# A change to a kernel

A Trainium2 kernel in raw Bass. Each change is traced through the code before it is run; then its result is given, and at the end why.

## The inputs

From the reference program:

~~~python
D_MODEL = 1024
BATCH = 1
SEQ = 128
DEPTH = 2
DEC_BATCH = 1
DEC_SEQ = 256
PAST_LEN = 128
GRID_W = 64
N_Q_HEADS = 8
N_KV_HEADS = 2
GQA_GROUP = N_Q_HEADS // N_KV_HEADS
HEAD_DIM = 64
AXIS_DIM = HEAD_DIM // 2
ATTN_WIDTH = N_Q_HEADS * HEAD_DIM
KV_WIDTH = N_KV_HEADS * HEAD_DIM
ROPE_THETA = 10000.0
Q_BLOCK = 128
HGRN_HEADS = 4
HGRN_K = 128
HGRN_V = 128
HGRN_WIDTH = HGRN_HEADS * HGRN_K
HGRN_CHUNK = 64
N_EXPERTS = 16
N_GROUPS = 4
EXPERTS_PER_GROUP = N_EXPERTS // N_GROUPS
TOP_K = 2
D_FF = 512
EPS = 1e-6
IN_WIDTHS = (ATTN_WIDTH, KV_WIDTH, KV_WIDTH, HGRN_WIDTH, HGRN_WIDTH, HGRN_WIDTH, HGRN_WIDTH, HGRN_WIDTH, D_MODEL, D_MODEL)
IN_COLS = ATTN_WIDTH + 2 * KV_WIDTH + 5 * HGRN_WIDTH + 2 * D_MODEL
kernel_name = 'hybrid_gqa_hgrn2_moe_diffusion_step'
F32 = jnp.float32
_drawn_inputs = setup_inputs
def setup_inputs(seed: int = 0) -> dict:
    key = jax.random.key(seed)
    ks = jax.random.split(key, 32)
    def nrm(k, shape, scale=1.0):
        return jax.random.normal(k, shape, F32) * scale
    return {
        'x_prompt': nrm(ks[0], (BATCH, SEQ, D_MODEL)),
        'x_sample': nrm(ks[1], (DEC_BATCH, DEC_SEQ, D_MODEL)),
        'cache_k': nrm(ks[2], (DEC_BATCH, DEPTH, N_KV_HEADS, PAST_LEN, HEAD_DIM)),
        'cache_v': nrm(ks[3], (DEC_BATCH, DEPTH, N_KV_HEADS, PAST_LEN, HEAD_DIM)),
        'state_fwd': nrm(ks[4], (DEC_BATCH, DEPTH, HGRN_HEADS, HGRN_K, HGRN_V), 0.5),
        'state_bwd': nrm(ks[5], (DEC_BATCH, DEPTH, HGRN_HEADS, HGRN_K, HGRN_V), 0.5),
        'c': nrm(ks[6], (DEC_BATCH, D_MODEL)),
        'c_ctx': nrm(ks[7], (D_MODEL,)),
        'norm1_w': 1.0 + nrm(ks[8], (DEPTH, D_MODEL), 0.02),
        'norm2_w': 1.0 + nrm(ks[9], (DEPTH, D_MODEL), 0.02),
        'w_mod': nrm(ks[10], (DEPTH, D_MODEL, 6 * D_MODEL), 0.5 * D_MODEL ** -0.5),
        'b_mod': nrm(ks[11], (DEPTH, 6 * D_MODEL), 0.02),
        'w_in': nrm(ks[12], (DEPTH, D_MODEL, IN_COLS), D_MODEL ** -0.5),
        'q_norm_w': 1.0 + nrm(ks[13], (DEPTH, HEAD_DIM), 0.02),
        'k_norm_w': 1.0 + nrm(ks[14], (DEPTH, HEAD_DIM), 0.02),
        'hgrn_lb_fwd': 1.0 + nrm(ks[15], (DEPTH, HGRN_WIDTH), 0.1),
        'hgrn_lb_bwd': 1.0 + nrm(ks[16], (DEPTH, HGRN_WIDTH), 0.1),
        'hgrn_norm_w': 1.0 + nrm(ks[17], (DEPTH, HGRN_V), 0.02),
        'w_br_attn': nrm(ks[18], (DEPTH, ATTN_WIDTH, D_MODEL), ATTN_WIDTH ** -0.5),
        'w_br_hgrn': nrm(ks[19], (DEPTH, HGRN_WIDTH, D_MODEL), HGRN_WIDTH ** -0.5),
        'w_out': nrm(ks[20], (DEPTH, D_MODEL, D_MODEL), D_MODEL ** -0.5),
        'w_router': nrm(ks[21], (D_MODEL, N_EXPERTS), D_MODEL ** -0.5),
        'b_router': nrm(ks[22], (N_EXPERTS,), 0.01),
        'w_exp_gate': nrm(ks[23], (DEPTH, N_EXPERTS, D_MODEL, D_FF), D_MODEL ** -0.5),
        'w_exp_up': nrm(ks[24], (DEPTH, N_EXPERTS, D_MODEL, D_FF), D_MODEL ** -0.5),
        'w_exp_down': nrm(ks[25], (DEPTH, N_EXPERTS, D_FF, D_MODEL), D_FF ** -0.5),
    }
def setup_inputs(seed=0):
    import zlib
    import numpy as np
    out = dict(_drawn_inputs(seed))
    spreads = {}
    factors = {'cache_k': 3.142,
     'state_fwd': 8.0,
     'state_bwd': 8.0,
     'norm1_w': 2.798,
     'q_norm_w': 8.0,
     'k_norm_w': 2.86,
     'hgrn_norm_w': 4.239}
    for name, (base, spread) in spreads.items():
        noise = np.random.default_rng([zlib.crc32(name.encode()), seed]).standard_normal(out[name].shape)
        drawn = base * np.exp(spread * noise) if base else spread * noise
        out[name] = __import__('jax').numpy.asarray(drawn.astype(out[name].dtype))
    for name, factor in factors.items():
        out[name] = (out[name] * factor).astype(out[name].dtype)
    return out
~~~

## The kernel

This version passes the check below. Parts that the changes do not touch are left out, as marked.

~~~python
from contextlib import ExitStack
import numpy as np
import concourse.bass as bass
from concourse import mybir
F32 = mybir.dt.float32
I32 = mybir.dt.int32
U8 = mybir.dt.uint8
ALU = mybir.AluOpType
ACT = mybir.ActivationFunctionType
AX = mybir.AxisListType
P = 128
D = 1024
KC = D // P
NT = 3
TOK = NT * P
DEPTH = 2
# ... lines 17 to 26 left out
YROWS = (NE + MAX_EXTRA) * BLK
XROWS = YROWS + BLK
FAR = 10000.0
NLOAD = NE - 2
XS = [len(range(s, NE, 3)) for s in (3, 4, 2)]
IDLE_TURN = 1
YS = [(NE + 1 - b) // 3 for b in range(3)]
MODS = 12
# ... lines 35 to 46 stand in the diff
    return (units + [("ga", 0)] + lev[:4] + [("ga", 1)] + lev[4:]
            + [("wba", 0), ("gh", 0), ("gh", 1), ("wbh", 0), ("wo", 0), ("wo", 1)])
MIX_UNITS = [mix_units(L) for L in range(DEPTH)]
MIX_SLOTS = 4
NU = [len(u) for u in MIX_UNITS]
UNIT_NO = [{u: n for n, u in enumerate(units)} for units in MIX_UNITS]
LAST_GROUP = {"q": NT - 1, "kv": NT - 1, "hq": HH - 1, "ff": HH - 1, "fb": HH - 1, "i": NT - 1, "g": NT - 1,
              "wba": KC - 1, "wbh": KC - 1}
def last_group(unit):
    kind, i = unit
    if kind == "mod":
        return unit
    if kind in ("ga", "gh"):
        return kind, 4 * i + 3
    return kind, 2 * (NT - 1) + i if kind == "wo" else LAST_GROUP[kind]
COL0 = {("q", 0): 0, ("kv", 0): 512, ("hq", 0): 768, ("ff", 0): 1280, ("fb", 0): 1792, ("i", 0): 2304,
        ("g", 0): 2816, ("ga", 0): 3328, ("ga", 1): 3840, ("gh", 0): 4352, ("gh", 1): 4864}
def mod_groups(first, last):
    return [("mod", m) for m in range(first, last)]
# ... lines 66 to 73 stand in the diff
    for j in range(KC):
        m = MOD_LEV * (L + 1) + j
        gs += [("ga", j)] + (after(m - 1) if j > 0 else []) + [("mod", m)]
    return (gs + after(m) + [("wba", j) for j in range(KC)] + [(k, j) for j in range(KC) for k in ("gh", "wbh")]
            + [("wo", n) for n in range(2 * NT)])
GROUPS = [groups(L) for L in range(DEPTH)]
ALL_GROUPS = [(L, g) for L in range(DEPTH) for g in GROUPS[L]]
GROUP_NO = {lg: n for n, lg in enumerate(ALL_GROUPS)}
def unit_slots(L):
    slots, held = [], [0] * MIX_SLOTS
    for n, u in enumerate(MIX_UNITS[L]):
        s = (n if L == 0 else (n + 3) % MIX_SLOTS) if n < MIX_SLOTS else held.index(min(held))
# ... lines 86 to 88 left out
UNIT_SLOT = [unit_slots(L)[0] for L in range(DEPTH)]
SLOT_LOADS = [[UNIT_SLOT[L].count(s) for s in range(9)] for L in range(DEPTH)]
EXPERT_LOADS = [6] * 2 + [5] * 7
FIRST_EXPERTS = [[4, 5] + sorted(range(MIX_SLOTS), key=lambda s: unit_slots(L)[1][s]) for L in range(DEPTH)]
# ... lines 93 to 95 left out
ATT_AT = {g: k for k, g in enumerate([("hq", 3)] + [("ff", h) for h in range(HH)] + [("fb", h) for h in range(HH)]
# ... lines 97 to 138 left out
def build(nc, a, o):
    y_prompt, y_sample, new_k, new_v, new_sf, new_sb = o
    mod_scr = nc.dram_tensor("mod_scr", [DEPTH, MODS, 2, 512], F32, kind="Internal").ap()
# ... lines 142 to 144 left out
    with ExitStack() as ctx:
        def sb(name, shape, dt=F32):
            return ctx.enter_context(nc.sbuf_tensor(name, shape, dt))
        def sem(name):
            return ctx.enter_context(nc.semaphore(name))
# ... lines 150 to 153 left out
        modb = sb("modb", [P, 3, 2, D])
        hrow = rows_nw[:, 0:NT * D].rearrange("p (t c) -> p t c", t=NT)
        nw = rows_nw[:, NT * D:(NT + 1) * D]
        hT = hT_gen[:, 0:KC * TOK].rearrange("p (k t) -> p k t", k=KC)
# ... lines 158 to 160 left out
        nwT = sb("nwT", [P, DEPTH, KC])
        modT = sb("modT", [P, DEPTH, 2, KC, 2])
        lbT = sb("lbT", [P, DEPTH, 2, HH])
        omT = sb("omT", [P, DEPTH, 2, HH])
        lbe = sb("lbe", [P, 4, 8])
        qnw = sb("qnw", [P, DEPTH, HD])
        knw = sb("knw", [P, DEPTH, HD])
        hnw = sb("hnw", [P, DEPTH, HK])
        cst = sb("cst", [P, KC, 2, 16])
        brow = sb("brow", [P, DEPTH, P])
# ... lines 171 to 173 left out
        mbias = sb("mbias", [P, DEPTH, 8, 8])
# ... lines 175 to 187 left out
        S = ring[:, 4:6, :].rearrange("p a b -> p (a b)")
        Q = S[:, 0:1536].rearrange("p (t c) -> p t c", t=NT)
        sg = Q
        Kd = S[:, 1536:2560].rearrange("p (b g u d) -> p b g u d", b=4, g=NKV, u=2)
        Vt = S[:, 2560:3072].rearrange("p (b c) -> p b c", b=4)
        qTa = S[:, 3072:4608].rearrange("p (r t) -> p r t", r=4)
        kT = S[:, 4608:5632].rearrange("p (g k) -> p g k", g=NKV)
        prob = S[:, 5632:7168].rearrange("p (b u k) -> p b u k", b=2, u=2)
        PT = S[:, 7168:7936].rearrange("p (u k) -> p u k", u=2)
        AT = S[:, 1536:3072].rearrange("p (s t) -> p s t", s=SEG)
        E = [S[:, 3072:4608], S[:, 4608:6144]]
        orow = E[1].rearrange("p (t c) -> p t c", t=NT)
        MB = modb[:, 0:2].rearrange("p a b c -> p (a b c)")
        attnT = MB[:, 0:1536].rearrange("p (r t) -> p r t", r=4)
        W = [S[:, 6144:7680], MB[:, 1536:3072]]
# ... lines 203 to 216 left out
        gs = gen[:, 2560:3328].rearrange("p (b t) -> p b t", b=2)
# ... lines 218 to 243 left out
        sc, sel, rank, top, oh0, oh1, selm, pos, t48, idxa = [ysb[0][:, NT * NE * i:NT * NE * (i + 1)] for i in range(10)]
        cmp1, cmp2 = gsil[:, 0:192], actb[:, 0:192]
        gsum, grank, gb = gs_(12), gs_(12), gs_(12)
        cnt, novf, ovs, ob = gs_(16), gs_(16), gs_(16), gs_(16)
        idxf, wsum, wrec, wlast = gs_(6), gs_(NT), gs_(NT), gs_(NT)
        assert off[0] <= 7192
        spare = (modb[:, 2].rearrange("p a b -> p (a b)"), gen[:, 7192:9240])
        results = S[:, 0:2 * NT * D].rearrange("p (t c d) -> p t c d", t=NT, c=2)
# ... lines 252 to 257 stand in the diff
        pS = ctx.enter_context(nc.psum_tensor("pS", [P, 2, 512], F32))
# ... lines 259 to 264 stand in the diff
        prow_silu = sem("prow_silu")
        prow_T = sem("prow_T")
        cst_ready = sem("cst_ready")
        lb_ready = sem("lb_ready")
        small_in = sem("small_in")
        x_in = sem("x_in")
        zeroed = sem("zeroed")
        layer_in = sem("layer_in")
# ... lines 273 to 275 left out
        mod_evac = sem("mod_evac")
# ... lines 277 to 279 left out
        mc_evac = sem("mc_evac")
# ... lines 281 to 288 left out
        hT_v = sem("hT_v")
        hT_a = sem("hT_a")
        group = sem("group")
# ... lines 292 to 408 left out
            return w[:, :].rearrange("p (k n) -> p k n", k=k)
        def gate_and_up(e):
            sg, su, _ = slots_of(e)
            wg = [rows_of(weights[sg], KC)[:, k, :] for k in range(KC)] if sg < 9 else \
                [rows_of(x, 4)[:, k, :] for x in spare for k in range(4)]
            return wg, [rows_of(weights[su], KC)[:, k, :] for k in range(KC)]
        def down_of(e):
            return rows_of(weights[slots_of(e)[2]], 4)
# ... lines 417 to 423 stand in the diff
            "hq": lambda L, i: (hgq_ready, HH * L + i + 1),
            "ff": lambda L, i: (f_sig, 2 * HH * L + i + 1),
            "fb": lambda L, i: (f_sig, 2 * HH * L + HH + i + 1),
            "i": lambda L, i: (vrow_ready, NT * L + i + 1),
            "g": lambda L, i: (sg_mul, NT * L + i + 1),
            "ga": lambda L, i: (ga_ready, KC * L + i + 1),
            "wba": lambda L, i: (wba_done, KC * L + i + 1),
            "gh": lambda L, i: (gh_ready, KC * L + i + 1),
            "wbh": lambda L, i: (wbh_done, KC * L + i + 1),
            "wo": lambda L, i: (wo_evac, 2 * NT * L + i + 1),
        }
# ... lines 435 to 441 stand in the diff
            return ap.unsqueeze(axis).broadcast_to(shape)
        @block.sync
        def _(sp):
            sp.dma_start(prow[0:8, :], a["c_ctx"].rearrange("(k c) -> k c", k=8)).then_inc(setup_in, 16)
            sp.dma_start(prow[8:16, :], a["c"].rearrange("b (k c) -> (b k) c", k=8)).then_inc(setup_in, 16)
            for d, n in enumerate(("hgrn_lb_fwd", "hgrn_lb_bwd")):
                sp.dma_start(prow[16 + 8 * d:24 + 8 * d, :],
# ... lines 449 to 453 left out
            def unit(L, name):
# ... lines 455 to 457 left out
                if kind == "mod":
                    c0 = 512 * (i % MODS)
                    src = a["w_mod"][i // MODS].rearrange("(k p) n -> p k n", p=P)[:, :, c0:c0 + 512]
                elif kind == "wba" or kind == "wbh":
                    dst = ring[:, s, :].rearrange("p (k n) -> p k n", k=4)
                    src = a["w_br_attn" if kind == "wba" else "w_br_hgrn"][L].rearrange("(k p) n -> p k n", p=P)
                elif kind == "wo":
                    src = a["w_out"][L].rearrange("(k p) n -> p k n", p=P)[:, :, 512 * i:512 * (i + 1)]
                else:
                    width = 256 if kind == "kv" else 512
                    c0 = COL0[name]
                    dst = dst[:, :, 0:width]
                    src = a["w_in"][L].rearrange("(k p) n -> p k n", p=P)[:, :, c0:c0 + width]
                sp.dma_start(dst, src).then_inc(landed[s], 16)
            def expert(L, e, s, part):
# ... lines 473 to 477 left out
                    dst = weights[s].rearrange("p (a m) -> p a m", a=2)
                return sp.dma_start(dst, src).then_inc(landed[s], 16)
            def token_rows(row, dst, s):
                sp.dma_start(dst, x_scr[row * BLK:(row + 1) * BLK, :].rearrange("r (h c) -> (r h) c", h=2)).then_inc(s, 16)
            def count_further(e):
                sp.reg_add(ov, ov, sp.value_load(nov[0:1, bass.ds(e, 1)], min_val=0, max_val=5))
            def further_done(e, gate_and_up=False):
# ... lines 485 to 498 stand in the diff
                    elif L > 0:
                        if n == 0:
                            sp.wait_ge(e_down, L * NE - 2)
                            further_done(NE - 3)
                            sp.wait_ge(yg_in[0], 32 * L)
                        if n == 1:
                            sp.wait_ge(e_down, L * NE)
# ... lines 506 to 509 left out
                    if (L, name) == (0, ("ff", 0)):
# ... lines 511 to 521 left out
                for slot in FIRST_EXPERTS[L]:
                    if slot < MIX_SLOTS:
                        last = max(n for n in range(NU[L]) if UNIT_SLOT[L][n] == slot)
                        sp.wait_ge(group, gno(L, last_group(MIX_UNITS[L][last])) + 1)
                    elif slot == MIX_SLOTS:
# ... lines 527 to 582 left out
                for hf in range(2):
                    sp.dma_start(weights[s][:, 2048 * hf:2048 * (hf + 1)], src[:, hf, :]
                                 ).then_inc((down_half, landed[s])[hf], 16)
                sp.wait_ge(mod_stored, 16 * (L + 1))
                for cnd in range(2):
                    sp.dma_start(modb[:, 2, cnd, :].rearrange("p (a n) -> p a n", a=2),
                                 bc(mod_scr[L, 10:12, cnd, :], [P, 2, 512], 0)).then_inc(gate2_in, 16)
            sp.wait_ge(x_done, NT * (DEPTH - 1) + 1)
            sp.dma_start(y_prompt[0], xs[:, 0, :]).then_inc(out_done, 16)
            for t in range(1, NT):
                sp.wait_ge(x_done, NT * (DEPTH - 1) + t + 1)
                sp.dma_start(y_sample[0, (t - 1) * P:t * P, :], xs[:, t, :]).then_inc(out_done, 16)
            sp.wait_ge(out_done, 16 * NT)
            sp.wait_ge(st_stored, 16 * 2 * DEPTH)
            sp.wait_ge(kv_stored, 16 * 2 * DEPTH)
        @block.gpsimd
        def _(pool):
# ... lines 600 to 606 left out
            def load_mod(L, v, dst, s):
                for cnd in range(2):
                    src = bc(mod_scr[L, 2 * v:2 * v + 2, cnd, :], [P, 2, 512], 0)
                    pool.dma_start(modb[:, dst, cnd, :].rearrange("p (a n) -> p a n", a=2), src).then_inc(s, 16)
# ... lines 611 to 615 left out
            for L in range(DEPTH):
                pool.dma_start(brow[0:6 * D // P, L, :], a["b_mod"][L].rearrange("(r c) -> r c", c=P)).then_inc(layer_in, 16)
            for L in range(DEPTH):
                for t in range(NT):
                    mean_root(ms_done, 2 * NT * L + t + 1, t, 1, rstd_done)
                if L == 0:
                    pool.wait_ge(landed[3], 16)
                    for n, (dst, name, w) in enumerate(((qnw, "q_norm_w", HD), (knw, "k_norm_w", HD), (hnw, "hgrn_norm_w", HK))):
                        for l in range(DEPTH):
# ... lines 625 to 627 left out
                    for l in range(DEPTH):
                        for cnd in range(2):
                            pool.dma_start(mbias[64 * cnd:64 * (cnd + 1), l, :, :],
                                           a["b_mod"][l, 512 * MOD_FIRST:512 * MODS].rearrange("(u j i) -> j u i", j=64, i=8)
# ... lines 632 to 642 left out
                for n in range(2 * NT):
                    isq, t = n < NT, n % NT
                    heads = NQ if isq else NKV
# ... lines 646 to 649 left out
                    x = Q[:, t, :].rearrange("p (h d) -> p h d", h=NQ) if isq else Kd[:, t, :, 0, :]
                    w = (qnw if isq else knw)[:, L, :]
# ... lines 652 to 667 left out
                    if not isq:
# ... lines 669 to 700 left out
                pool.wait_ge(group, gno(L, ("wba", KC - 1)) + 1)
# ... lines 702 to 710 left out
                pool.tensor_scalar(nw.rearrange("p (k c) -> p c k", k=KC),
                                   modb[:, 0, 1, :].rearrange("p (c k) -> p c k", k=KC), 1.0, None, ALU.mult
# ... lines 713 to 723 left out
                pool.wait_ge(landed[0], landed_e(L, 0, NE // 3))
# ... lines 725 to 730 left out
        def _(act):
            def sync_group(L, name):
                act.wait_ge(group, gno(L, name) + 1)
                return bank[gno(L, name) % 2]
            act.sem_inc(e_silu, 1)
            act.sem_inc(e_y, 1)
            act.sem_inc(xo_got, 1)
            act.sem_inc(e_ydma[2], 1)
            act.wait_ge(setup_in, 16 * 6)
# ... lines 740 to 746 stand in the diff
            further_l = act.alloc_register("act_further_layer")
# ... lines 748 to 756 stand in the diff
                b = m % 2
                act.wait_ge(mod_evac, m + 1)
                act.wait_ge(part_in[b], 16 * rows_before(m, b))
                act.dma_start(part_scr[b].rearrange("q c n -> (q c) n"),
                              modb[0:P:16, 2, 0, 512 * b:512 * (b + 1)]).then_inc(part_out[b], 16)
            def parts_load(m):
                b = m % 2
                act.wait_ge(part_out[b], 16 * (rows_before(m, b) + 1))
                act.wait_ge(mod_summed, ROW_MODS.index(m) // 8)
                act.dma_start(mparts[:, ROW_MODS.index(m) % 8, :, :],
                              part_scr[b].rearrange("q c (j i) -> (c j) q i", i=8)).then_inc(part_in[b], 16)
            def rows_store(L):
                act.wait_ge(mod_summed, L + 1)
                act.dma_start(mod_scr[L, MOD_FIRST:MODS].rearrange("u c (j i) -> (c j) u i", i=8),
# ... lines 771 to 780 left out
            def mods_behind(L, kind):
                if L == 0 and kind in MOD_BEHIND:
                    m = MOD_BEHIND[kind]
                    mod_copy(L, m)
                    mod_copy(L, m + 1)
                    parts_store(m)
                    parts_store(m + 1)
            def hT_half(n, t):
                act.wait_ge(hT_made, 2 * NT * n + 2 * t + 2)
                act.copy(hT[:, 4:8, t * P:(t + 1) * P],
                         bank[3 + 2 * t].rearrange("p (k t) -> p k t", k=4)).then_inc(hT_a, 1)
# ... lines 792 to 798 left out
            def norm1_out(L, t):
                cnd = min(t, 1)
                act.wait_ge(hT_made, 2 * NT * 2 * L + 2 * t + 2)
                act.wait_ge(mc_evac, MOD_FIRST * (L + 1))
                for k in range(4, KC):
                    ins = act.activation(hT[:, k, t * P:(t + 1) * P], bank[3 + 2 * t][:, P * (k - 4):P * (k - 3)],
                                         ACT.Identity, bias=modT[:, L, 0, k, cnd:cnd + 1],
                                         scale=modT[:, L, 1, k, cnd:cnd + 1])
                ins.then_inc(hT_a, 1)
# ... lines 808 to 820 left out
            def att(L, k):
                if k < ATT_STEPS:
                    nk = P if k % NT == 0 else 3 * P
                    c0 = 80 + 8 * (k % 2)
# ... lines 825 to 827 left out
                    for u in range(2):
                        act.activation(prob[:, k % 2, u, 0:nk], bank[2 + u][:, 0:nk], ACT.Exp,
                                       bias=stat[:, c0 + 2 + u:c0 + 3 + u], scale=float(HD) ** -0.5,
                                       accum_out=stat[:, c0 + 4 + u:c0 + 5 + u]).then_inc(at_exp, 1)
# ... lines 832 to 834 left out
                    if k >= 2:
                        act.wait_ge(at_out, ATT_STEPS * L + k - 1)
                    act.copy(PT[:, 1, 0:nk], bank[5][:, 0:nk]).then_inc(at_PTa, 1)
            def lev(L, s):
                if s < LEV_STEPS:
                    for side in range(2):
                        act.wait_ge(lv_D, 2 * (NLEV * L + s - 1) + side + 1)
                        x = LR[s % 2][side]
# ... lines 843 to 853 stand in the diff
                    norm1_out(L, 0)
                    norm1_square(L, 1)
                    norm1_square(L, 2)
                for t in range(min(L, 1), NT):
                    norm1_out(L, t)
                for h in range(HH - 1):
                    sync_group(L, ("hq", h))
                    act.activation(qh[:, h * TOK:(h + 1) * TOK], bank[gno(L, ("hq", h)) % 2][:, 0:TOK],
# ... lines 862 to 870 left out
                ps = sync_group(L, ("hq", HH - 1))
                act.activation(qh[:, (HH - 1) * TOK:HH * TOK], ps[:, 0:TOK], ACT.Sigmoid).then_inc(sig_done, 1)
                att(L, 0)
                mods_behind(L, "hq")
                if L > 0:
                    act.wait_ge(st_stored, 16 * 2 * L)
                for d, kind in enumerate(("ff", "fb")):
                    for h in range(HH):
                        ps = sync_group(L, (kind, h))
# ... lines 880 to 882 left out
                        if d == 0 and h == 1:
                            rows_behind(L, "hq", parts_load)
# ... lines 885 to 891 left out
                for t in range(NT):
                    ps = sync_group(L, ("i", t))
                    act.copy(v_rows[:, t, :], ps).then_inc(vrow_ready, 1)
                    att(L, ATT_AT[("i", t)])
                    if t == 1:
                        rows_behind(L, "fb", parts_load)
                mods_behind(L, "i")
                for t in range(NT):
                    ps = sync_group(L, ("g", t))
# ... lines 901 to 903 left out
                for j in range(KC):
                    ps = sync_group(L, ("ga", j))
# ... lines 906 to 915 left out
                    mod_copy(L, m)
# ... lines 917 to 936 left out
                for j in range(KC):
                    ps = sync_group(L, ("gh", j))
                    if j >= 2:
                        act.wait_ge(merged, KC * L + j - 1)
                    act.activation(gs[:, j % 2, :], ps[:, 0:TOK], ACT.Sigmoid).then_inc(gh_ready, 1)
# ... lines 942 to 1010 left out
        def _(dve):
# ... lines 1012 to 1016 left out
            def sync_group(L, name):
                dve.wait_ge(group, gno(L, name) + 1)
                return bank[gno(L, name) % 2]
# ... lines 1020 to 1033 left out
            lr = lraw[:, :].rearrange("p (d l h) -> p l d h", d=2, l=DEPTH)
            lb4 = lbe[:, :, :].rearrange("p n (d h) -> p n d h", d=2)
            link(dve.tensor_tensor(lb4[:, 0], lr[:, 0], lr[:, 1], ALU.max))
            for l in range(DEPTH):
# ... lines 1038 to 1049 left out
            def norm_scale(L):
                dve.wait_ge(mods_in, 16 * 4 * (L + 1))
                dve.wait_ge(nw_in, 16 * (L + 1))
                for cnd in range(2):
                    ins = dve.scalar_tensor_tensor(modb[:, 1, cnd, :], modb[:, 1, cnd, :], 1.0, nw[:, :],
                                                   ALU.add, ALU.mult)
                link(ins)
            def hT_half(n, t):
                dve.wait_ge(hT_made, 2 * NT * n + 2 * t + 1)
                dve.tensor_copy(hT[:, 0:4, t * P:(t + 1) * P],
                                bank[2 + 2 * t].rearrange("p (k t) -> p k t", k=4)).then_inc(hT_v, 1)
            def mod_cols(m):
                l, v, k0 = m // MODS, m % MODS // 2, 4 * (m % 2)
                ps = sync_group(0, ("mc", m))[:, 0:8].rearrange("p (k c) -> p k c", c=2)
                dst = modT[:, l, v, k0:k0 + 4, :]
                if v == 0:
                    ins = dve.tensor_copy(dst, ps)
                else:
                    ins = dve.scalar_tensor_tensor(dst, ps, 1.0, bc(nwT[:, l, k0:k0 + 4], [P, 4, 2], 2),
                                                   ALU.add, ALU.mult)
                ins.then_inc(mc_evac, 1)
# ... lines 1071 to 1083 left out
            def norm1_out(L, t):
                cnd = min(t, 1)
                dve.wait_ge(hT_made, 2 * NT * 2 * L + 2 * t + 1)
                for k in range(4):
                    ins = dve.tensor_scalar(hT[:, k, t * P:(t + 1) * P],
                                            bank[2 + 2 * t][:, P * k:P * (k + 1)],
                                            modT[:, L, 1, k, cnd:cnd + 1], modT[:, L, 0, k, cnd:cnd + 1],
                                            ALU.mult, ALU.add)
                ins.then_inc(hT_v, 1)
            def gated(L, t, hf):
# ... lines 1094 to 1096 left out
                link(dve.tensor_tensor(y_gated[:, half], bank[2 + 2 * t + hf], modb[:, 2, min(t, 1), half], ALU.mult))
# ... lines 1098 to 1110 left out
            def last_scaled(L, hf):
                t, c = NT - 1, slice(64 * hf, 64 * hf + 64)
                h = hrow[:, t, :].rearrange("p (k c) -> p c k", k=KC)
                x, scale = (v.rearrange("p (c k) -> p c k", k=KC) for v in (xs[:, t, :], modb[:, 1, 1, :]))
                dve.tensor_tensor(h[:, c, :], x[:, c, :], scale[:, c, :], ALU.mult).then_inc(u_ready, 1)
            def norm2(L, t):
# ... lines 1117 to 1119 left out
                x, scale, shift = (v.rearrange("p (c k) -> p c k", k=KC)
                                   for v in (xs[:, t, :], modb[:, 1, min(t, 1), :], modb[:, 0, min(t, 1), :]))
                link(dve.scalar_tensor_tensor(h, x, stat[:, t:t + 1], scale, ALU.mult, ALU.mult))
                dve.tensor_tensor(h, h, shift, ALU.add).then_inc(h_ready, 1)
            def att(L, k):
                if k < ATT_STEPS:
                    nk = P if k % NT == 0 else 3 * P
                    c0 = 80 + 8 * (k % 2)
                    dve.wait_ge(at_scores, ATT_STEPS * L + k + 1)
                    link(dve.tensor_reduce(stat[:, c0:c0 + 2], pS[:, :, 0:nk], AX.X, ALU.max))
                    dve.tensor_scalar(stat[:, c0 + 2:c0 + 4], stat[:, c0:c0 + 2], -float(HD) ** -0.5, None,
                                      ALU.mult).then_inc(at_max, 1)
                    dve.wait_ge(at_exp, 2 * (ATT_STEPS * L + k + 1))
                    link(dve.reciprocal(stat[:, c0 + 6:c0 + 8], stat[:, c0 + 4:c0 + 6]))
                    for u in range(2):
                        x = prob[:, k % 2, u, 0:nk]
                        ins = dve.tensor_scalar(x, x, stat[:, c0 + 6 + u:c0 + 7 + u], None, ALU.mult)
# ... lines 1137 to 1147 left out
            def lev(L, s):
# ... lines 1149 to 1152 left out
                elif s < LEV_STEPS:
# ... lines 1154 to 1172 left out
            def wba(L, j):
                ps = sync_group(L, ("wba", j))
                dve.wait_ge(ga_ready, KC * (L + 1))
                dve.tensor_tensor(mergedT[:, j, :], ps[:, 0:TOK], mergedT[:, j, :], ALU.mult).then_inc(wba_done, 1)
            def fin(L, i, dst, src):
                dve.wait_ge(fin_E, 4 * L + i + 1)
                dve.tensor_tensor(dst, dst, src, ALU.mult).then_inc(fin_W, 1)
            def kd_evac(L, i):
                dve.wait_ge(kd_T, 4 * L + i + 1)
                dve.wait_ge(fin_E, 4 * L + 3 + i // 2)
                dve.tensor_copy(kdT[i // 2][:, i % 2, :], bank[2 + i]).then_inc(kd_Tv, 1)
            further = dve.alloc_register("dve_further")
# ... lines 1185 to 1202 stand in the diff
                    norm1_mean(L, 0)
                    norm1_rows(L, 0)
                    dve.wait_ge(mc_evac, MOD_FIRST * (L + 1))
                    combine(L - 1, 1)
                    norm1_out(L, 0)
                    norm1_mean(L, 1)
                    norm1_rows(L, 1)
                    combine(L - 1, 2)
                    norm1_out(L, 1)
                    norm1_mean(L, 2)
                    norm1_rows(L, 2)
                    norm1_out(L, 2)
                for d in range(2):
                    dve.memset(Cs[d][:, :, 0:1], 0.0)
# ... lines 1217 to 1223 stand in the diff
                        ins = dve.tensor_copy(Vt[:, t, :], ps[:, P:2 * P])
                    ins.then_inc(qkv_evac, 1)
                    dve.wait_ge(qkv_evac, 2 * NT * L + n + 1)
                    sq = scratch[:, 1024:1024 + heads * HD].rearrange("p (h d) -> p h d", h=heads)
                    link(dve.tensor_tensor(sq, x, x, ALU.mult))
                    ms = stat[:, 16 + 8 * n:16 + 8 * n + heads]
                    link(dve.tensor_reduce(ms, sq, AX.X, ALU.add))
                    dve.tensor_scalar(ms, ms, 1.0 / HD, EPS, ALU.mult, ALU.add).then_inc(qk_ms, 1)
                def hq(h):
                    ps = sync_group(L, ("hq", h))
# ... lines 1234 to 1237 left out
                for h in range(HH - 1):
                    hq(h)
# ... lines 1240 to 1243 left out
                hq(HH - 1)
                att(L, 0)
                for d, kind in enumerate(("ff", "fb")):
# ... lines 1247 to 1259 left out
                for t in range(NT):
                    ps = sync_group(L, ("g", t))
# ... lines 1262 to 1266 left out
                for s in range(LEV_STEPS + 2):
                    lev(L, s)
                    m = MOD_LEV * (L + 1) + s - 1
                    if s > 0 and m < MOD_LEV * (L + 2) and m in COL_MODS:
                        mod_cols(m)
# ... lines 1272 to 1309 left out
                for j in range(KC):
                    ps = sync_group(L, ("wbh", j))
                    dve.wait_ge(gh_ready, KC * L + j + 1)
                    dve.tensor_tensor(gs[:, j % 2, :], ps[:, 0:TOK], gs[:, j % 2, :], ALU.mult).then_inc(wbh_done, 1)
                    dve.wait_ge(wbh_done, KC * L + j + 1)
                    dve.tensor_tensor(mergedS[:, j, :], mergedT[:, j, :], gs[:, j % 2, :], ALU.add).then_inc(merged, 1)
# ... lines 1316 to 1318 left out
                for n in range(2 * NT):
                    i, t = n % 2, n // 2
                    ps = sync_group(L, ("wo", n))
                    dve.tensor_tensor(wo_tmp[:, n % 2, :], ps, modb[:, 2, min(t, 1), 512 * i:512 * (i + 1)],
# ... lines 1323 to 1331 left out
                    elif i == 1:
# ... lines 1333 to 1352 left out
                dve.memset(pos[:, 0:NE], 0.0)
# ... lines 1354 to 1363 left out
                def ranks(out, x, n):
# ... lines 1365 to 1369 left out
                    before = const[:, C_BEFORE:C_BEFORE + 16]
# ... lines 1371 to 1373 left out
                    link(dve.tensor_tensor(b3, b3, bc(before, [P, n, 16], 1), ALU.mult))
# ... lines 1375 to 1400 left out
                dve.tensor_copy(pos, bank[4][:, 0:NT * NE])
# ... lines 1402 to 1410 left out
                link(dve.scalar_tensor_tensor(t3(idxa), t3(pos), float(BLK), bc(ob, [P, NT, NE], 1),
                                              ALU.is_ge, ALU.mult))
                link(dve.tensor_tensor(idxa, idxa, pos, ALU.add))
# ... lines 1414 to 1479 left out
            for t in range(NT):
                combine(DEPTH - 1, t)
        @block.tensor
        def _(pe):
            def transpose(out, in_, n=P):
                return pe.transpose(out, in_, ident[0:n, 0:n])
            def unit_in(L, name):
                s, n = landed_n(L, name)
                pe.wait_ge(landed[s], n)
# ... lines 1489 to 1495 left out
            def start_group(L, name):
                n = gno(L, name)
# ... lines 1498 to 1500 left out
            def finish_group(ins):
                ins.then_inc(group, 1)
            def mod(L, m):
                w = unit_in(L, ("mod", m))
                ps = start_group(L, ("mod", m))
                if m == 0:
                    pe.wait_ge(layer_in, 16 * DEPTH)
# ... lines 1508 to 1511 left out
                for q in range(4 if m in COL_MODS else 0):
                    r = 4 * (m % MODS) + q
                    ins = pe.matmul(ps[32 * q:32 * q + 32, P * q:P * (q + 1)], ident[:, r:r + 1].broadcast_to([P, 32]),
                                    brow[:, m // MODS, :], start=False, stop=True)
                finish_group(ins)
            def mod_pair(j, before_second):
                banks = []
                for hf in range(2):
# ... lines 1520 to 1527 stand in the diff
                            ins = pe.matmul(banks[i][32 * q:32 * q + 32, :],
                                            cst[:, 4 * hf + q, :, :].rearrange("p c r -> p (c r)"),
                                            pair_of(j)[:, 4 * hf + q, 512 * i:512 * (i + 1)], start=(hf == 0), stop=(hf == 1))
                        if m == 0 and hf == 0:
                            pe.wait_ge(layer_in, 16 * DEPTH)
                        for q in range(4 if hf == 0 else 0):
                            r = 4 * m + q
                            pe.matmul(banks[i][32 * q:32 * q + 32, P * q:P * (q + 1)], ident[:, r:r + 1].broadcast_to([P, 32]),
# ... lines 1536 to 1543 stand in the diff
                    mod(L, m)
# ... lines 1545 to 1551 stand in the diff
                finish_group(ins)
            def rows(L, name, w, width, t, turn_at=None):
                ps = start_group(L, name)
                for k in range(KC):
                    if k == turn_at:
                        norm_turn(2 * L, t + 1)
                    ins = pe.matmul(ps[:, 0:width], hT[:, k, t * P:(t + 1) * P], w[:, k, 0:width],
                                    start=(k == 0), stop=(k == KC - 1))
                finish_group(ins)
            def cols(L, name, w, c0, src, nk):
                ps = start_group(L, name)
                for k in range(nk):
                    ins = pe.matmul(ps[:, 0:TOK], w[:, k, c0:c0 + P], src[:, k, :], start=(k == 0), stop=(k == nk - 1))
                finish_group(ins)
            def norm_turn(n, t):
                pe.wait_ge(h_ready, NT * n + t + 1)
                turned_rows(t)
# ... lines 1569 to 1574 left out
            def idle_products(n, b):
                for _ in range(n):
                    pe.matmul(bank[b], ident, const[:, 0:512], start=True, stop=True)
            def logits(L, t):
                pe.wait_ge(hT_v, NT * (2 * L + 1) + t + 1)
                pe.wait_ge(hT_a, NT * (2 * L + 1) + t + 1)
                dst = bank[2][:, P * t:P * (t + 1)] if t < NT - 1 else bank[6][:, 0:P]
                for j in range(2):
                    for q in range(4):
                        k = 2 * q + j
                        ins = pe.matmul(dst[32 * q:32 * q + 32, :], wr[:, k:k + 2, :].rearrange("p a e -> p (a e)"),
                                        hT[:, k, P * t:P * (t + 1)], start=(j == 0), stop=(j == 1))
# ... lines 1587 to 1671 left out
            def turn(dst, src, n, c0=0):
                for c in range(c0, n):
# ... lines 1674 to 1681 left out
                ins.then_inc(y_sum, 1)
            further = pe.alloc_register("pe_further")
            pe.reg_mov(further, 0)
            pe.sem_inc(v_pe, V0)
            pe.wait_ge(setup_in, 16 * 6)
            pe.wait_ge(prow_silu, 1)
            transpose(bank[2][:, 0:48], prow[:, :], 48).then_inc(prow_T, 1)
            pe.wait_ge(cst_ready, 1)
# ... lines 1690 to 1705 stand in the diff
                        w = unit_in(L, ("q", 0))
                    rows(L, ("q", t), w, 512, t, KC - 2 if L > 0 and t + 1 < NT else None)
                w = unit_in(L, ("kv", 0))
                for t in range(NT):
                    rows(L, ("kv", t), w, 256, t)
                w = unit_in(L, ("hq", 0))
                for h in range(HH - 1):
                    cols(L, ("hq", h), w, P * h, hT, KC)
# ... lines 1714 to 1723 left out
                cols(L, ("hq", HH - 1), w, P * (HH - 1), hT, KC)
# ... lines 1725 to 1727 left out
                mods_behind(L, "hq")
                for kind in ("ff", "fb"):
                    w = unit_in(L, (kind, 0))
                    for h in range(HH):
                        cols(L, (kind, h), w, P * h, hT, KC)
# ... lines 1733 to 1742 left out
                for j in range(KC):
                    if j % 4 == 0:
                        w = unit_in(L, ("ga", j // 4))
                    cols(L, ("ga", j), w, P * (j % 4), hT, KC)
                    m = MOD_LEV * (L + 1) + j
                    if j > 0 and m - 1 in COL_MODS:
                        mod_cols(L, m - 1)
                    lev(L, j)
                    mod(L, m)
                if m in COL_MODS:
                    mod_cols(L, m)
# ... lines 1754 to 1789 left out
                for j in range(KC):
                    if j == 4:
                        wh = unit_in(L, ("gh", 1))
                    cols(L, ("gh", j), wh, P * (j % 4), hT, KC)
# ... lines 1794 to 1798 left out
                for n in range(2 * NT):
# ... lines 1800 to 1809 left out
                    if n >= 2 * (NT - 1):
                        norm_turn(2 * L + 1, i)
# ... lines 1812 to 1824 left out
                idle_products(5, 4)
# ... lines 1826 to 1830 left out
                idle_products(1, 5)
                pe.wait_ge(e_P, L + 1)
                for i in range(2):
                    bank_read(gno(L, GROUPS[L][-1]) - i)
# ... lines 1835 to 1840 left out
                def expert_of(p, c, turned=True):
# ... lines 1842 to 1845 left out
                    if sg < 9:
                        pe.wait_ge(landed[sg], p * 16 + landed_e(L, sg, nth_load(c, 0)))
# ... lines 1848 to 1851 left out
                    pe.wait_ge(landed[su], p * 16 + landed_e(L, su, nth_load(c, 1)))
# ... lines 1853 to 1862 left out
                    pe.wait_ge(landed[sd], p * 16 + landed_e(L, sd, nth_load(c, 2)))
# ... lines 1864 to 1869 left out
                def further_blocks(e, c, x, before=()):
# ... lines 1871 to 1873 left out
                    with pe.If(more > 0):
                        for i in before:
                                pe.wait_ge(landed[slots_of(c)[i]], landed_e(L, slots_of(c)[i], nth_load(c, i)))
# ... lines 1877 to 1890 left out
                def last_expert():
# ... lines 1892 to 1896 left out
                    pe.wait_ge(landed[sg], landed_e(L, sg, nth_load(e, 0)))
                    pe.wait_ge(e_silu, n + 1)
                    block64(bank[2], None, xT[0], wg, None).then_inc(e_gate, 1)
                    pe.wait_ge(landed[su], landed_e(L, su, nth_load(e, 1)))
# ... lines 1901 to 1906 left out
                    down64(bank[1], aT, down_of(e), {0: (down_half, 16 * (L + 1)),
                                                     2: (landed[sd], landed_e(L, sd, nth_load(e, 2)))}).then_inc(e_down, 1)
# ... lines 1909 to 1915 left out
                    for t in range(NT):
                        for u in range(2 if L + 1 == DEPTH or t < NT - 1 else 1):
# ... lines 1918 to 1929 left out
_INS = ["x_prompt", "x_sample", "cache_k", "cache_v", "state_fwd", "state_bwd", "c", "c_ctx", "norm1_w", "norm2_w",
        "w_mod", "b_mod", "w_in", "q_norm_w", "k_norm_w", "hgrn_lb_fwd", "hgrn_lb_bwd", "hgrn_norm_w", "w_br_attn",
        "w_br_hgrn", "w_out", "w_router", "b_router", "w_exp_gate", "w_exp_up", "w_exp_down"]
_OUTS = [(1, P, D), (1, 2 * P, D), (1, DEPTH, NKV, P, HD), (1, DEPTH, NKV, P, HD),
         (1, DEPTH, HH, HK, HK), (1, DEPTH, HH, HK, HK)]
# ... lines 1935 to 1953 left out
~~~

## The check

Each version is built for the chip and then run in the instruction-level simulator with its race detector on. The run must end, and the outputs must be finite and agree with the reference within bounds. A version can fail by a data race, a semaphore race, a deadlock, NaN or inf, wrong values, a read of memory that it has not written, or a refusal by the build. The simulator fills memory that was never written with NaN and refuses most reads of bytes that still belong to an earlier tile.

## Change 1, to the kernel above

~~~diff
--- before.py
+++ after.py
@@ -35,12 +35,13 @@
 MOD_FIRST = 4
 MOD_BEHIND = {"hq": 4, "fb": 6}
 MOD_LEV = 8
-COL_MODS = [0, 1, 2, 3, 12, 13, 14, 15]
+MOD_ORDER = [0, 2, 1, 3] + list(range(4, DEPTH * MODS))
+COL_MODS = [0, 2, 1, 3, 12, 13, 14, 15]
 ROW_MODS = [m for m in range(DEPTH * MODS) if m not in COL_MODS]
 def mix_units(L):
     lev = [("mod", MOD_LEV * (L + 1) + j) for j in range(KC)]
-    units = [("mod", m) for m in range(MOD_FIRST)] if L == 0 else []
-    for kind in ("q", "kv", "hq", "ff", "fb", "i", "g"):
+    units = [("mod", m) for m in MOD_ORDER[:MOD_FIRST]] if L == 0 else [("q", 0)]
+    for kind in ("kv", "hq", "ff", "fb", "i", "g"):
         units.append((kind, 0))
         if L == 0 and kind in MOD_BEHIND:
             units += [("mod", MOD_BEHIND[kind] + i) for i in range(2)]
@@ -66,8 +67,8 @@
 def groups(L):
     def after(m):
         return [("mc", m)] if m in COL_MODS else []
-    gs = [(k, 2 * j + i) for j in range(MOD_FIRST // 2) for k in ("mod", "mc") for i in range(2)] if L == 0 else []
-    for kind in ("q", "kv", "hq", "ff", "fb", "i", "g"):
+    gs = [(k, m) for j in range(2) for k in ("mod", "mc") for m in (j, j + 2)] if L == 0 else [("q", t) for t in range(NT)]
+    for kind in ("kv", "hq", "ff", "fb", "i", "g"):
         gs += [(kind, i) for i in range(HH if kind in ("hq", "ff", "fb") else NT)]
         if L == 0 and kind in MOD_BEHIND:
             gs += mod_groups(MOD_BEHIND[kind], MOD_BEHIND[kind] + 2)
@@ -252,6 +253,7 @@
         y_gated = xT01.rearrange("p e k s -> p (e k s)")
         diag = [[xrow[2][:, P * t:P * (t + 1)] for t in range(NT)], [ysb[1][:, P * t:P * (t + 1)] for t in range(NT)]]
         zeros = S[:, 7936:8192]
+        first_q = S[:, 3072:7168].rearrange("p (k n) -> p k n", k=KC)
         shiftT = stat[:, 16:24]
         sel_counts = ysb[0][:, NT * NE * 6:NT * NE * 6 + (NT + 1) * NE]
         pG = [ctx.enter_context(nc.psum_tensor(f"pG{i}", [P, 512], F32)) for i in range(2)]
@@ -259,6 +261,9 @@
         pX = [ctx.enter_context(nc.psum_tensor(f"pX{i}", [P, 512], F32)) for i in range(4)]
         bank = [pG[0][:, :], pG[1][:, :], pS[:, 0, :], pS[:, 1, :]] + [x[:, :] for x in pX]
         landed = [sem(f"landed{s}") for s in range(9)]
+        first_q_in = [sem("first_q_in0"), sem("first_q_in1")]
+        first_q_done = sem("first_q_done")
+        pair_in = sem("pair_in")
         spare_in = sem("spare_in")
         down_half = sem("down_half")
         setup_in = sem("setup_in")
@@ -417,7 +422,7 @@
         def gno(L, name):
             return GROUP_NO[L, name]
         EVAC = {
-            "mod": lambda L, i: (mod_evac, i + 1),
+            "mod": lambda L, i: (mod_evac, MOD_ORDER.index(i) + 1),
             "mc": lambda L, i: (mc_evac, COL_MODS.index(i) + 1),
             "q": lambda L, i: (qkv_evac, 2 * NT * L + i + 1),
             "kv": lambda L, i: (qkv_evac, 2 * NT * L + NT + i + 1),
@@ -435,7 +440,8 @@
         def pair_of(j):
             return ring[:, 2 * j:2 * j + 2, :].rearrange("p s x -> p (s x)").rearrange("p (k n) -> p k n", k=KC)
         def mod_parts(m):
-            return modb[:, 2, 0, 512 * (m % 2):512 * (m % 2 + 1)]
+            b = MOD_ORDER.index(m) % 2
+            return modb[:, 2, 0, 512 * b:512 * (b + 1)]
         def rows_before(m, parity):
             return len([i for i in ROW_MODS if i < m and i % 2 == parity])
         def bc(ap, shape, axis):
@@ -485,14 +491,21 @@
                 count_further(e)
                 sp.wait_ge(v_pe, sp.snap(ov) * 4 + (V0 - 2 if gate_and_up else V0))
             def mod_pair(j, hf):
-                c0 = 1024 * j
-                sp.dma_start(pair_of(j)[:, 4 * hf:4 * hf + 4, :],
-                             a["w_mod"][0].rearrange("(k p) n -> p k n", p=P)[:, 4 * hf:4 * hf + 4, c0:c0 + 1024]
-                             ).then_inc(landed[2 * j + hf], 16)
+                for i in range(2):
+                    c0 = 512 * j + 1024 * i
+                    sp.dma_start(pair_of(j)[:, 4 * hf:4 * hf + 4, 512 * i:512 * (i + 1)],
+                                 a["w_mod"][0].rearrange("(k p) n -> p k n", p=P)[:, 4 * hf:4 * hf + 4, c0:c0 + 512]
+                                 ).then_inc((landed[2 * j + hf], pair_in)[i], 16)
+            def q_half(hf):
+                sp.dma_start(first_q[:, 4 * hf:4 * hf + 4, :],
+                             a["w_in"][0].rearrange("(k p) n -> p k n", p=P)[:, 4 * hf:4 * hf + 4, 0:512]
+                             ).then_inc(first_q_in[hf], 16)
             for L in range(DEPTH):
                 for n, name in enumerate(MIX_UNITS[L]):
                     if L == 0 and n < MOD_FIRST:
                         mod_pair(n // 2, n % 2)
+                        if n % 2 == 1:
+                            q_half(n // 2)
                         continue
                     if n >= MIX_SLOTS:
                         sp.wait_ge(group, gno(L, last_group(MIX_UNITS[L][held_before(L, n)])) + 1)
@@ -740,7 +753,6 @@
             act.activation(prow[0:16, :], prow[0:16, :], ACT.Silu).then_inc(prow_silu, 1)
             act.wait_ge(lb_ready, 1)
             act.activation(lbe[:, 1:3, :], lbe[:, 1:3, :], ACT.Exp).then_inc(lb_ready, 1)
-            act.wait_ge(landed[0], 16)
             act.dma_start(xs[:, 0, :], a["x_prompt"][0]).then_inc(x_in, 16)
             act.dma_start(xs[:, 1:3, :], a["x_sample"][0].rearrange("(t p) c -> p t c", p=P)).then_inc(x_in, 16)
             further = act.alloc_register("act_further")
@@ -748,9 +760,11 @@
             act.reg_mov(further, 0)
             def mod_copy(L, m):
                 ps = sync_group(L, ("mod", m))
-                if m - 2 in COL_MODS:
-                    act.wait_ge(group, gno(0, ("mc", m - 2)) + 1)
-                elif m >= 2:
+                pos = MOD_ORDER.index(m)
+                before = MOD_ORDER[pos - 2] if pos >= 2 else None
+                if before in COL_MODS:
+                    act.wait_ge(group, gno(0, ("mc", before)) + 1)
+                elif pos >= 2:
                     act.wait_ge(part_out[m % 2], 16 * rows_before(m, m % 2))
                 act.copy(mod_parts(m), ps).then_inc(mod_evac, 1)
             def parts_store(m):
@@ -843,11 +857,9 @@
                         act.activation(x, x, ACT.Exp).then_inc(lv_E, 1)
             for L in range(DEPTH):
                 if L == 0:
-                    for m in range(2):
-                        mod_copy(L, m)
                     for t in range(NT):
                         norm1_square(L, t)
-                    for m in range(2, MOD_FIRST):
+                    for m in MOD_ORDER[:MOD_FIRST]:
                         mod_copy(L, m)
                 else:
                     norm1_square(L, 0)
@@ -1185,18 +1197,17 @@
             dve.reg_mov(further, 0)
             for L in range(DEPTH):
                 if L == 0:
-                    for m in range(2):
-                        mod_cols(m)
                     for t in range(NT):
                         norm1_mean(L, t)
                     for t in range(NT):
                         norm1_rows(L, t)
-                    mod_cols(2)
-                    dve.wait_ge(mc_evac, 3)
-                    norm1_out(L, 0)
-                    mod_cols(3)
-                    for t in range(1, NT):
+                    for m in MOD_ORDER[0:2]:
+                        mod_cols(m)
+                    dve.wait_ge(mc_evac, 2)
+                    for t in range(NT):
                         norm1_out(L, t)
+                    for m in MOD_ORDER[2:4]:
+                        mod_cols(m)
                     dve.wait_ge(small_in, SMALL_LOADS)
                 else:
                     combine(L - 1, 0)
@@ -1217,7 +1228,11 @@
                 for n in range(2 * NT):
                     isq, t = n < NT, n % NT
                     heads = NQ if isq else NKV
-                    ps = sync_group(L, ("q" if isq else "kv", t))
+                    if isq and L == 0:
+                        dve.wait_ge(first_q_done, t + 1)
+                        ps = bank[2 + 2 * t]
+                    else:
+                        ps = sync_group(L, ("q" if isq else "kv", t))
                     x = Q[:, t, :].rearrange("p (h d) -> p h d", h=NQ) if isq else Kd[:, t, :, 0, :]
                     ins = dve.tensor_copy(x, ps[:, 0:heads * HD].rearrange("p (h d) -> p h d", h=heads))
                     if not isq:
@@ -1520,8 +1535,9 @@
                     if hf == 1:
                         before_second()
                     pe.wait_ge(landed[2 * j + hf], 16)
+                    pe.wait_ge(pair_in, 16 * (2 * j + hf + 1))
                     for i in range(2):
-                        m = 2 * j + i
+                        m = j + 2 * i
                         if hf == 0:
                             banks.append(start_group(0, ("mod", m)))
                         for q in range(4):
@@ -1536,8 +1552,11 @@
                                       brow[:, 0, :], start=False, stop=False)
                         if hf == 1:
                             finish_group(ins)
-                for i in range(2):
-                    mod_cols(0, 2 * j + i)
+            def first_q_products(t, hf):
+                for k in range(4 * hf, 4 * hf + 4):
+                    ins = pe.matmul(bank[2 + 2 * t], hT[:, k, t * P:(t + 1) * P], first_q[:, k, :],
+                                    start=(k == 0), stop=(k == KC - 1))
+                return ins
             def mods_behind(L, kind):
                 if L == 0 and kind in MOD_BEHIND:
                     m = MOD_BEHIND[kind]
@@ -1545,7 +1564,7 @@
                     mod(L, m + 1)
             def mod_cols(L, m):
                 ps = start_group(L, ("mc", m))
-                pe.wait_ge(mod_evac, m + 1)
+                pe.wait_ge(mod_evac, MOD_ORDER.index(m) + 1)
                 for c in range(4):
                     ins = pe.matmul(ps[:, 2 * c:2 * c + 2], mod_parts(m)[:, P * c:P * (c + 1)],
                                     const[:, C_SEL:C_SEL + 32:16], start=True, stop=True)
@@ -1690,16 +1709,27 @@
             for L in range(DEPTH):
                 if L == 0:
                     idle_products(3, 7)
-                    mod_pair(0, lambda: idle_products(2, 7))
-                    idle_products(2, 7)
-                    mod_pair(1, lambda: norm_turn(2 * L, 0))
-                    for t in range(1, NT):
-                        norm_turn(2 * L, t)
+                    mod_pair(0, lambda: [norm_turn(0, t) for t in range(NT)])
+                    for m in MOD_ORDER[0:2]:
+                        mod_cols(0, m)
+                    pe.wait_ge(first_q_in[0], 16)
+                    for t in range(NT - 1):
+                        pe.wait_ge(hT_v, t + 1)
+                        first_q_products(t, 0)
+                    mod_pair(1, lambda: None)
+                    pe.wait_ge(hT_v, NT)
+                    first_q_products(NT - 1, 0)
+                    for m in MOD_ORDER[2:4]:
+                        mod_cols(0, m)
+                    pe.wait_ge(first_q_in[1], 16)
+                    for t in range(NT):
+                        pe.wait_ge(hT_a, t + 1)
+                        first_q_products(t, 1).then_inc(first_q_done, 1)
                 w = None
                 if L > 0:
                     norm_turn(2 * L, 0)
                     outputs_summed(L - 1, NT - 1, 1)
-                for t in range(NT):
+                for t in range(NT if L > 0 else 0):
                     pe.wait_ge(hT_v, NT * 2 * L + t + 1)
                     pe.wait_ge(hT_a, NT * 2 * L + t + 1)
                     if w is None:
~~~

### Trace

1. Hunks in order.
 - `MOD_ORDER = [0, 2, 1, 3, ...]`, and `COL_MODS` reordered. Layer 0 `MIX_UNITS` loses `("q", 0)`. `groups(0)` becomes mod0, mod2, mc0, mc2, mod1, mod3, mc1, mc3, kv.
 - New view `first_q = S[:, 3072:7168]`. New semaphores `first_q_in[0..1]`, `first_q_done`, `pair_in`.
 - `EVAC["mod"]` and `mod_parts` go by position.
 - SP: `mod_pair` issues two DMAs per half, one on `landed[2j+hf]` and one on `pair_in`; `q_half` is added.
 - ACT: the wait on `landed[0]` before the x loads is gone; `mod_copy` guards go by position; squares come before copies.
 - DVE: rows come before `mod_cols`; three `norm1_out` follow `mc_evac` 2; q is read from banks 2, 4, 6.
 - PE: the `pair_in` wait, `m = j + 2 * i`, `first_q_products`, a new prologue, and no `rows` for q in layer 0.

2. Group numbers. mod0=0, mod2=1, mc0=2, mc2=3, mod1=4, mod3=5, mc1=6, mc3=7, kv0=8. PE finishes m=0 then m=2 in the hf=1 loop, then runs `mod_cols(0, 0)` and `mod_cols(0, 2)`, then m=1 and 3, then mc1 and mc3. Issue order equals the list order. Bank parity is 0,1,0,1,0,1,0,1,0, consistent on both sides.

3. Evacuation values. ACT copies 0,2,1,3, so `mod_evac` is 1..4; `MOD_ORDER.index(i) + 1` gives 1,3,2,4 for i=0,1,2,3. That matches. DVE runs mc 0,2,1,3, and `COL_MODS.index(i) + 1` matches as well. From m=4 on, position equals m, so `parts_store`'s `b = m % 2` still agrees with `mod_parts`.

4. Reuse of the `mod_parts` halves. Position 2 (m=1) overwrites the half of m=0; `before` is 0 and the wait is on group mc0. Position 3 waits on mc2. m=4 has before=1 and waits on mc1; m=5 waits on mc3. For positions 0 and 1 `before` is None, and neither branch waits. All four reuses are covered.

5. Does the column split give what `norm1_out` reads? v = m // 2: mods 0,1 are the shift and 2,3 the scale; k0 = 4 * (m % 2). Mods 0 and 2 therefore give both for k 0..3, which is what DVE reads after `mc_evac` 2. ACT reads k 4..7 after `mc_evac` 4. The DMA source is c0 = 512j + 1024i, which is column block m = j + 2i, the same m as PE uses. Bias row `r = 4 * m + q` follows m.

6. Ring slots reloaded. The k 0..3 half of pair 0 fills slot 0 and serves mods 0 and 2. A reload keyed on unit `("mod", 0)` waits for group 0 to finish, which occurs in the hf=1 loop, after every hf=0 matmul has been issued. Matmuls complete in program order by the Trainium skill's TensorE page, so slot 0 is free then. Slot 1 is keyed on mod2, finished last of that pair. Slots 2 and 3 are alike.

7. Can the prologue deadlock? PE between halves waits `h_ready` 1..3; DVE now produces rows before any `mod_cols`, and ACT squares before copying, so nothing on that path needs mod 0. Then mc0 needs `mod_evac` 1, from ACT after its squares. `hT_v` 1 and 2 need `mc_evac` 2 and the turns, both earlier. mod1's bank needs `mc_evac` 1. mc1 needs `mod_evac` 3. `hT_a` needs `mc_evac` 4, which DVE reaches after its three `norm1_out`. No cycle is visible.

8. Banks 2, 4, 6. Product t writes bank 2+2t after `hT_v` reaches t+1, incremented by the last DVE read of that bank. Upper turned rows remain in banks 3, 5, 7 for ACT, untouched. Each q bank holds one accumulation, start at k=0 and stop at k=7, with 512 fp32 columns filling one bank. DVE reads after `first_q_done` t+1. Could PE reuse those banks first? DVE evacuates kv after all q, and hq1's group start needs kv2's evacuation, so later work on those banks after hq follows the reads.

9. `first_q` is 8 × 512 = 4096 columns, 3072 to 7168 of S, clear of Q, Kd, Vt and `zeros`. It overlaps qTa, kT and prob, which attention needs after hq; by step 8 those come after the products. The two halves have separate semaphores, each waited at 16. Remaining aliases in lines 203-216 are not printed.

10. `pair_in`. SP issues, with no wait between the four calls, `.then_inc((landed[2 * j + hf], pair_in)[i], 16)`. The i=1 DMAs for (0,0), (0,1), (1,0), (1,1) all increment one semaphore by 16. PE waits `pair_in` at `16 * (2 * j + hf + 1)`: 16, 32, 48, 64. Does `landed[...]` help? It covers only the i=0 DMA, in columns 0..511. Does the SP queue order completions? The Trainium skill's DMA page says completion is not FIFO per issuing engine, and that two in-flight DMAs sharing one semaphore can satisfy a threshold with a mixture of their increments before the earlier has landed.

11. By hand: DMA (0,0,1) may stand at 10 of 16 while (0,1,1) has posted 6. `pair_in` is 16, PE passes, and reads `pair_of(0)[:, 0:4, 512:1024]` with rows missing. The same holds at 32 and 48; only 64 is the full total. No SP wait makes a later DMA's issue follow PE's earlier wait. By contrast, `setup_in` at 16*6 and `layer_in` at 16*DEPTH are waited at their full totals.

12. The removed ACT wait on `landed[0]` protected no destination: `xs` is unrelated to ring slot 0, and the x loads keep `x_in`.

13. Ranking. Order, banks, columns and slots hold. The one fault is `pair_in`: its first wait, at 16, can be met by increments of different DMAs on any schedule that issues them together. The stale read of weights is its consequence, so the detector should name the semaphore first. Forecast: a semaphore race at the first `pair_in` wait.

Verdict before the run: it fails with a semaphore race (chance of passing: 12 in 100).

### Result

The version failed with a semaphore race.

~~~text
SemaphoreRace: PE (I-5941) waits for semaphore $112 pair_in >= 16, which can be met by SP (I-60) (incremented it to 16) and also by SP (I-67) (incremented it to 64): on hardware the wait may pass after either.
~~~

## Trying a fix

Steps 10 and 11 found this: PE's `pair_in >= 16` (I-5941) can be met by SP's I-60 (count 16) or with increments of I-67 (count 64). Every half needs its own count; one semaphore per half leaves the `landed` totals, on which later reloads depend, unchanged.

~~~diff
--- before.py
+++ after.py
@@ -264,5 +264,5 @@
         first_q_in = [sem("first_q_in0"), sem("first_q_in1")]
         first_q_done = sem("first_q_done")
-        pair_in = sem("pair_in")
+        pair_in = [sem(f"pair_in{n}") for n in range(4)]
         spare_in = sem("spare_in")
         down_half = sem("down_half")
@@ -496,5 +496,5 @@
                     sp.dma_start(pair_of(j)[:, 4 * hf:4 * hf + 4, 512 * i:512 * (i + 1)],
                                  a["w_mod"][0].rearrange("(k p) n -> p k n", p=P)[:, 4 * hf:4 * hf + 4, c0:c0 + 512]
-                                 ).then_inc((landed[2 * j + hf], pair_in)[i], 16)
+                                 ).then_inc((landed[2 * j + hf], pair_in[2 * j + hf])[i], 16)
             def q_half(hf):
                 sp.dma_start(first_q[:, 4 * hf:4 * hf + 4, :],
@@ -1536,5 +1536,5 @@
                         before_second()
                     pe.wait_ge(landed[2 * j + hf], 16)
-                    pe.wait_ge(pair_in, 16 * (2 * j + hf + 1))
+                    pe.wait_ge(pair_in[2 * j + hf], 16)
                     for i in range(2):
                         m = j + 2 * i
~~~

Each `pair_in` semaphore now receives one DMA's 16 increments, and PE waits for all 16, so no other transfer can satisfy the wait. Group order, banks and `landed` counts stay as they were. Three more semaphores are needed. The remaining risk is a fault hidden behind this one, above all an unprinted alias, such as `Cs` or `scratch`, touching `first_q` early. Chance of passing: 76 in 100.

The patched version passed the check.

The pass confirms that one semaphore per half cures the race; the patched version was not run on a chip. All four second-block DMAs may still be in flight together, and the reordering and `first_q` stay, so the patch adds no order and gives up only three more semaphores. The early alias of `first_q` that the forecast feared, a guess at left-out lines, did not show in the simulator.

## Why change 1 failed

The rule is the Trainium skill's, on its DMA page: completion is not FIFO per issuing engine, and two DMAs in flight on one semaphore can fill a count before the earlier has fully landed. Before the change each half was one DMA with no other in flight on `landed[2 * j + hf]`, and PE's wait for 16 covered all its columns. After it, a chip could read columns 512 to 1023 of any half but the last before they are all there; that harm was not tried on a chip.

The trace in hindsight. The forecast was right. Steps 10 and 11 decided it. The patched version keeps the reordering, the banks and `first_q`, and its pass showed no fault in them in the simulator. Step 8's view of later users of banks 2, 4 and 6, step 9's view of aliases of `first_q`, and step 12's view of `xs` rested partly on left-out lines. Step 9 also passed over `E`, `W[0]` and `results`, printed views of `S` that overlap `first_q`; the pass showed no harm from them in the simulator. The trace named no second fault, and the runs showed none.

To carry over. When several DMAs increment one semaphore, check for each wait that every increment it does not count is ordered after the wait or after the increments it counts. Where one is ordered after neither, use separate semaphores, order the DMAs, or wait for the full total.
